# A change to a kernel

A Trainium2 kernel in Tile. Each change is traced through the code before it is run; then its result is given, and at the end why.

## The inputs

From the reference program:

~~~python
D_MODEL = 2048
BATCH = 1
SEQ = 256
DEPTH = 1
CTX_LEN = 256
GRID_W = 64
D_CONV = D_MODEL // 2
CONV_WIDTH = 31
CONV_PAD = (CONV_WIDTH - 1) // 2
D_HGRN = D_MODEL // 2
HGRN_HEAD_DIM = 128
HGRN_HEADS = D_HGRN // HGRN_HEAD_DIM
HGRN_CHUNK = 64
D_FF = 4 * D_MODEL
N_MOD = 6
EPS = 1e-6
D_IN = 5 * D_HGRN + 2 * D_CONV + 2 * D_MODEL
kernel_name = 'hybrid_conformer_hgrn2_diffusion_block'
_drawn_inputs = setup_inputs
def setup_inputs(seed: int = 0) -> dict:
    key = jax.random.key(seed)
    ks = jax.random.split(key, 24)
    f32 = jnp.float32
    def nrm(k, shape, scale):
        return jax.random.normal(k, shape, f32) * scale
    def gain(k, shape):
        return 1.0 + 0.05 * jax.random.normal(k, shape, f32)
    return {
        'x': nrm(ks[0], (BATCH, SEQ, D_MODEL), 1.0),
        'c': nrm(ks[1], (BATCH, D_MODEL), 1.0),
        'ctx': nrm(ks[2], (BATCH, CTX_LEN, D_MODEL), 1.0),
        'c_ctx': nrm(ks[3], (D_MODEL,), 1.0),
        'w_mod': nrm(ks[4], (DEPTH, D_MODEL, N_MOD * D_MODEL), 0.5 * D_MODEL ** -0.5),
        'b_mod': nrm(ks[5], (DEPTH, N_MOD * D_MODEL), 0.02),
        'norm_pre_mix': gain(ks[6], (DEPTH, D_MODEL)),
        'norm_post_mix': gain(ks[7], (DEPTH, D_MODEL)),
        'norm_pre_mlp': gain(ks[8], (DEPTH, D_MODEL)),
        'norm_post_mlp': gain(ks[9], (DEPTH, D_MODEL)),
        'w_in': nrm(ks[10], (DEPTH, D_MODEL, D_IN), D_MODEL ** -0.5),
        'conv_dw_w': nrm(ks[11], (DEPTH, CONV_WIDTH, D_CONV), CONV_WIDTH ** -0.5),
        'conv_dw_b': nrm(ks[12], (DEPTH, D_CONV), 0.02),
        'conv_ln_g': gain(ks[13], (DEPTH, D_CONV)),
        'conv_ln_b': nrm(ks[14], (DEPTH, D_CONV), 0.02),
        'conv_pw_w': nrm(ks[15], (DEPTH, D_CONV, D_MODEL), D_CONV ** -0.5),
        'hgrn_lb_logits': nrm(ks[16], (2, DEPTH + 1, D_HGRN), 0.5),
        'hgrn_norm_g': gain(ks[17], (DEPTH, D_HGRN)),
        'hgrn_out_w': nrm(ks[18], (DEPTH, D_HGRN, D_MODEL), D_HGRN ** -0.5),
        'w_out': nrm(ks[19], (DEPTH, D_MODEL, D_MODEL), D_MODEL ** -0.5),
        'mlp_w1': nrm(ks[20], (DEPTH, D_MODEL, D_FF), D_MODEL ** -0.5),
        'mlp_w2': nrm(ks[21], (DEPTH, D_FF, D_MODEL), D_FF ** -0.5),
    }
def setup_inputs(seed=0):
    import zlib
    import numpy as np
    out = dict(_drawn_inputs(seed))
    spreads = {}
    factors = {'ctx': 5.557,
     'c_ctx': 6.981,
     'norm_pre_mix': 3.022,
     'norm_post_mix': 3.584,
     'norm_pre_mlp': 3.554,
     'norm_post_mlp': 3.82,
     'conv_dw_b': 20.792,
     'conv_ln_g': 23.655,
     'conv_ln_b': 61.48,
     'hgrn_lb_logits': 6.371,
     'hgrn_norm_g': 5.442}
    for name, (base, spread) in spreads.items():
        noise = np.random.default_rng([zlib.crc32(name.encode()), seed]).standard_normal(out[name].shape)
        drawn = base * np.exp(spread * noise) if base else spread * noise
        out[name] = __import__('jax').numpy.asarray(drawn.astype(out[name].dtype))
    for name, factor in factors.items():
        out[name] = (out[name] * factor).astype(out[name].dtype)
    return out
~~~

## The kernel

This version passes the check below. Parts that the changes do not touch are left out, as marked.

~~~python
import collections
from contextlib import ExitStack
import numpy as np
import concourse.bass as bass
import concourse.tile as tile
from concourse import mybir
F32 = mybir.dt.float32
F32R = mybir.dt.float32r
I32 = mybir.dt.int32
U8 = mybir.dt.uint8
AF = mybir.ActivationFunctionType
ALU = mybir.AluOpType
P = 128
T = 256
D = 2048
KT = D // P
DH = 1024
NH = 8
CW = 31
PAD = 15
GW = 64
ROWS = T // GW
EPS = 1e-6
TW = 1024
PAGE = 1024
NPAGE = 30
AHEAD = 4
LAST = 3
FIRST = 3
END = 6
WARM = 28
PB = 4
LIVE = 3
RAWS = 5
KP = 12
WHOLE = 2
FETCH = 13
_PACK = [("c", 16), ("cc", 16), ("bmod", 96), ("g_pm", 16), ("g_pl", 16),
         ("dww", 8 * CW), ("dwb", 8), ("lng", 8), ("lnb", 8), ("lbl", 32), ("hng", 8), ("ident", 128)]
_OFF = {}
_o = 0
for _n, _w in _PACK:
    _OFF[_n] = (_o, _w)
    _o += _w
NPACK = _o
LEVELS = (1, 2, 4, 8, 16, 32)
class Stream:
    def __init__(self, kn):
        self.kn = kn
        self.items = []
        self.done = 0
        self.behind = []
        self.ready = collections.deque()
        self.raws = collections.deque()
        self.dma = None
    def add(self, ap, paged=False):
        self.items.append((ap, None, paged))
    def add_whole(self, ap, paged=False):
        self.items.append((ap, "whole", paged))
    def add_gemv(self, ap, fn):
        self.items.append((ap, fn, False))
    def fetch(self):
        ap, fn, paged = self.items[self.done + len(self.raws)]
        kn = self.kn
        if fn == "whole" and paged:
            raw = kn.page(F32, "rawpage")[:, :TW]
        else:
            raw = kn.wp.tile([P, TW], F32, name="raw", tag="raw", bufs=RAWS)
        with ExitStack() as after:
            if kn.queued is not None and self.dma is not None:
                after.enter_context(kn.tc.issue_after(self.dma.ins))
            self.dma = kn.nc.sync.dma_start(raw, ap)
        self.raws.append(raw)
    def fetch_to(self, n):
        while len(self.raws) < n:
            out = [fn == "whole" and paged for _, fn, paged in self.items[self.done:self.done + len(self.raws) + 1]]
            if out.count(False) > RAWS or out.count(True) > FETCH - RAWS:
                return
            self.fetch()
    def whole(self):
        self.fetch_to(1)
        self.done += 1
        return self.raws.popleft()
    def prepare(self, behind=()):
        self.fetch_to(1)
        ap, fn, paged = self.items[self.done]
# ... lines 87 to 96 left out
        else:
            hi = kn.wp.tile([P, TW], F32R, name="whi", tag="whi", bufs=AHEAD)
            lo = kn.wp.tile([P, TW], F32R, name="wlo", tag="wlo", bufs=AHEAD)
# ... lines 100 to 107 left out
        self.ready.append((hi, lo))
    def next(self, ahead=AHEAD):
        while len(self.ready) < ahead and self.done < len(self.items):
            self.prepare()
        while ahead > 1 and self.done < len(self.items) and self.items[self.done][1] is not None:
            self.prepare()
        return self.ready.popleft()
class Kernel:
    def __init__(self, ctx, tc, a, out):
# ... lines 117 to 120 left out
        self.wp = ctx.enter_context(tc.tile_pool(name="wp", bufs=1))
        self.pg = ctx.enter_context(tc.tile_pool(name="pg", bufs=1))
        self.sp = ctx.enter_context(tc.tile_pool(name="sp", bufs=1))
        self.cp = ctx.enter_context(tc.tile_pool(name="cp", bufs=1))
        self.dr = ctx.enter_context(tc.tile_pool(name="dr", bufs=1, space=bass.MemoryType.DRAM))
        self.ps = ctx.enter_context(tc.tile_pool(name="ps", bufs=1, space=bass.MemoryType.PSUM))
# ... lines 127 to 129 left out
        self.queued = None
    def push(self, gen):
        self.bg.append(gen)
        return gen
    def pump(self, us):
        self.credit = max(self.credit, min(self.credit + us, 2.5))
        for gen in list(self.bg)[:LIVE]:
            while self.credit > 0:
                try:
                    with self.tc.issue_after(self.los[-2].ins):
                        cost = next(gen)
                except StopIteration:
                    self.bg.remove(gen)
                    break
                if cost is None:
                    break
                self.credit -= abs(cost)
                if cost < 0:
                    break
    def finish(self, gen):
        while gen in self.bg:
            self.credit = 100.0
            self.pump(0.0)
        self.credit = 0.0
    def pe(self, fn, *args, **kw):
        with ExitStack() as after:
            if self.queued:
                after.enter_context(self.tc.issue_after(self.queued[-1]))
            ins = fn(*args, **kw)
        if self.queued is not None:
            self.queued.append(ins.ins)
        return ins
    def page(self, dt, name):
        return self.pg.tile([P, PAGE], dt, name=name, tag="page", bufs=NPAGE)
    def bank(self):
        return self.ps.tile([P, 512], F32, name="bank", tag="bank", bufs=8)
    def small(self, n, name):
        if n <= T:
            return self.sp.tile([P, T], F32, name=name, tag="t1", bufs=7)[:, :n]
        if n <= 512:
            return self.sp.tile([P, 512], F32, name=name, tag="t2", bufs=5)[:, :n]
        return self.page(F32, name)[:, :n]
    def at(self, pages, b, n=1):
        return pages[b // PB][:, (b % PB) * T:(b % PB + n) * T]
    def pages(self, n, dt, name):
        return [self.page(dt, f"{name}{j}") for j in range(n)]
    def parts(self, n, name):
        pages = [self.page(F32R, f"{name}{j}") for j in range(n // 2)]
        return [pages[b // 2][:, (b % 2) * 512:(b % 2 + 1) * 512] for b in range(n)]
    def operand(self, parts):
        return lambda k: (parts[k][:, :T], parts[k][:, T:], parts[k])
    def split_parts(self, src, parts, b, n):
        for j in range(n):
            self.split(src[:, j * T:(j + 1) * T], parts[b + j][:, :T], parts[b + j][:, T:])
    def total(self, acc, out):
        t = self.small(T, "terms")
        self.nc.scalar.copy(out=t, in_=acc[:, T:])
        self.nc.vector.tensor_tensor(out, acc[:, :T], t, op=ALU.add)
    def totals(self, accs, out):
        for j, acc in enumerate(accs):
            self.total(acc, out[:, j * T:(j + 1) * T])
        return out
    def split(self, src, hi, lo):
        return self.nc.scalar.activation(out=hi, in_=src, func=AF.Copy), self.nc.vector.tensor_tensor(lo, src, hi.bitcast(F32), op=ALU.subtract)
    def mm3(self, out, w, x, first, last):
        mm = self.nc.tensor.matmul
        self.pe(mm, out, w[0], x[0], start=first, stop=False)
        self.pe(mm, out, w[0], x[1], start=False, stop=False)
        self.pe(mm, out, w[1], x[0], start=False, stop=last)
    def mm2(self, bank, w, x, ks, nk):
        nc = self.nc
        cut = lambda i: slice(i * P, (i + 1) * P)
        for i, k in enumerate(ks):
            nc.tensor.matmul(bank, w[0][:, cut(i)], x(k)[2], start=(k == 0), stop=False)
        for i, k in enumerate(ks):
            nc.tensor.matmul(bank[:, T:], w[1][:, cut(i)], x(k)[0], start=False, stop=(k == nk - 1))
    def mm3r(self, out, x, w, first, last):
        mm = self.nc.tensor.matmul
        self.pe(mm, out, x[0], w[0], start=first, stop=False)
        self.pe(mm, out, x[0], w[1], start=False, stop=False)
        self.pe(mm, out, x[1], w[0], start=False, stop=last)
    def blocks(self, n, x, nk, evac, us, group=2, first=0):
        for b0 in range(first, first + n, group):
            accs = []
            for j in range(group):
                accs.append(self.bank())
                for h in range(nk // 8):
                    hi, lo = self.stream.next()
                    self.mm2(accs[j], (hi, lo), x, range(8 * h, 8 * h + 8), nk)
                    if h < nk // 8 - 1 or j < group - 1:
                        self.pump(us)
            evac(b0, accs)
            self.pump(us)
    def tokens(self, x, evac, us, end=False, nk=KT, groups=2, pairs=False, pre=None, halves=False, begin=None, turnwise=False):
        order = [(tb, j) for j in range(2) for tb in range(2)] if pairs else [(tb, j) for tb in range(2) for j in range(2)]
        def banks(g):
            accs = [self.bank() for _ in range(4)]
            def part(w, k, tb, j):
                xh, xl = x(k)[:2]
                t, c = slice(tb * P, (tb + 1) * P), slice(j * 512, (j + 1) * 512)
                self.mm3r(accs[2 * tb + j], (xh[:, t], xl[:, t]), (w[0][:, c], w[1][:, c]), k == 0, k == (nk - END if end and g == groups - 1 and halves and (tb, j) == order[-1] else nk) - 1)
            return accs, part
        ahead = nk // 2 if turnwise else 0
        begun = []
        for g in range(groups if ahead else 0):
            begun.append(banks(g))
            for k in range(ahead):
                if pre is not None:
                    pre(g, k)
                w = self.stream.next(AHEAD)
                for tb, j in order:
                    begun[g][1](w, k, tb, j)
                self.pump(us)
        for g in range(groups):
            last = end and g == groups - 1
            n = nk - (END if last else LAST)
            accs, part = begun[g] if ahead else banks(g)
            for k in range(ahead, n):
                if pre is not None:
                    pre(g, k)
                w = self.stream.next(AHEAD)
                for tb, j in order:
                    part(w, k, tb, j)
                self.pump(us)
            ws = [self.stream.next(min(AHEAD, nk - k) if last else AHEAD) for k in range(n, nk)]
            if last and begin is not None:
                next(begin)
                for tb, j in order[:3]:
                    for k, w in enumerate(ws):
                        part(w, n + k, tb, j)
                for tb, j in order[:3]:
                    evac(tb, 2 * g + j, accs[2 * tb + j])
                self.queued = []
                for k, w in enumerate(ws):
                    if k == END - 1:
                        next(begin)
                    part(w, n + k, 1, 1)
                next(begin)
# ... lines 268 to 287 left out
            self.pump(us)
    def cut(self, pages, tb, c):
        return pages[2 * tb + c // 2][:, (c % 2) * 512:(c % 2 + 1) * 512]
    def squares(self, out, src):
        junk = self.small(src.shape[-1], "junk")
        self.nc.scalar.activation(out=junk, in_=src, func=AF.Square, accum_out=out)
    def squares2(self, out, src):
        junk = self.small(512, "junk")
        h = src.shape[-1] // 2
        self.nc.scalar.activation(out=junk[:, :h], in_=src[:, :h], func=AF.Square, accum_out=out[:, 0:1])
        s = src[:, h:]
        self.nc.vector.scalar_tensor_tensor(junk[:, h:], s, 1.0, s, op0=ALU.mult, op1=ALU.mult, accum_out=out[:, 1:2])
    def rstd_tok(self, parts):
        r = self.cp.tile([P, 1], F32, name="rtok", tag="rtok", bufs=4)
        self.summed = self.nc.vector.tensor_reduce(r, parts, axis=mybir.AxisListType.X, op=ALU.add)
        return r, *self.rstd(r, r, 1.0 / D)
    def rstd(self, ms, out, scale):
        nc = self.nc
        sqrt = nc.scalar.activation(out=out, in_=ms, func=AF.Sqrt, scale=scale, bias=self.eps)
        return sqrt, nc.vector.reciprocal(out=out, in_=out)
    def run(self):
        nc, a = self.nc, self.a
        pack = self.cp.tile([P, NPACK], F32, name="pack")
# ... lines 311 to 314 left out
        self.mean = self.cp.tile([P, P], F32, name="mean")
        nc.vector.memset(self.mean, 1.0 / DH)
        self.ones_r = self.cp.tile([P, P], F32R, name="ones_r")
        nc.scalar.activation(out=self.ones_r, in_=self.mean, func=AF.Copy, scale=float(DH))
        self.eps = self.cp.tile([P, 1], F32, name="eps")
        nc.vector.memset(self.eps, EPS)
        self.vp = []
        self.modv = self.cp.tile([P, 2 * KT], F32, name="modv")
        self.dot = self.cp.tile([P, 64], F32, name="dot")
# ... lines 324 to 327 left out
        sc = self.cp.tile([P, 32], F32, name="silu_c")
# ... lines 329 to 333 left out
        self.lb = self.cp.tile([P, 16], F32, name="lb")
        self.lbm = self.cp.tile([P, 16], F32, name="lbm")
        mx = self.cp.tile([P, 16], F32, name="lb_mx")
        e2 = self.cp.tile([P, 32], F32, name="lb_e")
# ... lines 338 to 347 left out
        st = self.stream = Stream(self)
# ... lines 349 to 368 left out
        for i in range(2):
            for h in range(2):
                for k in range(KT):
                    gq.append((a["wm1"][(i * KT + k) * 2 + h], lambda raw, i=i, k=k, h=h: self.gemv(raw, i, k, h)))
        def gemv(n):
            for _ in range(n):
                if gq:
                    st.add_gemv(*gq.popleft())
        def w_in(b):
            for h in range(2):
                st.add(a["wi1"][2 * b + h])
        for j in range(9, 16):
            st.add(a["wi0"][j])
            gemv(2)
        for b in range(16, 24):
            w_in(b)
            gemv(1 + (b < 18))
        for h in range(1, 8):
            w_in(h)
            gemv(2)
            w_in(8 + h)
            gemv(2)
        for b in range(32):
            st.add(a["wi2"][b])
            gemv(b % 8 in (1, 4, 6))
        for b in range(80):
            st.add(a["wi2"][2 * KT + b])
            gemv(b > 45 and b % 6 == 0 or b < 16 and b % 3 == 1)
        for nm in ("who", "wpw"):
            for b in range(16):
                st.add(a[nm][b])
                gemv(b % 8 in (1, 4, 6))
        for b in range(32):
            st.add(a["wo"][b], paged=32 - END <= b < 32 - LAST)
            gemv(b % 2 and len(gq) > 2 * KT)
        assert len(gq) == 2 * KT
        def w1(q):
            for b in range(32):
                st.add(a["w1"][q * 32 + b], paged=q == 0 and 0 < b < FIRST)
                if b % 6 == 5:
                    gemv(1)
        def w2(q):
            for b in range(32):
                st.add(a["w2"][q * 32 + (b // 8 % 2 * 2 + b // 16) * 8 + b % 8], paged=q == 3 and 32 - END <= b < 32 - LAST)
                if b % 6 == 5:
                    gemv(1)
        for q in range(4):
            w1(q)
            w2(q)
        assert not gq
        bc = lambda r, n: r.rearrange("p (o t) -> p o t", o=1).broadcast_to([P, n, T])
        xt = [self.pages(4, F32, "x") for i in range(2)]
        xT = self.pages(8, F32, "xT")
        hp, hparts = [], [[], []]
        r4 = self.cp.tile([P, 4], F32, name="r4")
        first = self.cp.tile([P, 1], F32, name="first")
        ssq0 = self.cp.tile([P, 8], F32, name="ssq0")
# ... lines 426 to 434 left out
                self.pe(nc.tensor.transpose, out=ps[:, n * P:(n + 1) * P], in_=sc[:, i * KT + k:i * KT + k + 1].broadcast_to([P, P]), identity=v["ident"])
            nc.scalar.copy(out=srow[:, i * 512:(i + 1) * 512], in_=ps)
        st.fetch_to(FETCH)
        def block(k):
            return xT[k // 2][:, k % 2 * 512:(k % 2 + 1) * 512]
# ... lines 440 to 455 left out
                                self.pe(nc.tensor.transpose, out=ps[:, j * T + tb * P:j * T + (tb + 1) * P], in_=xt[i][2 * tb + h][:, o:o + P], identity=v["ident"])
# ... lines 457 to 471 left out
                    self.pe(nc.tensor.transpose, out=ps[:, o:o + P], in_=r4[:, 2 * i + tb:2 * i + tb + 1].broadcast_to([P, P]), identity=v["ident"])
            nc.vector.tensor_copy(rrow, ps)
        def normed(k, *behind):
            x = block(k)
            with ExitStack() as after:
                for ins in behind:
                    after.enter_context(self.tc.issue_after(ins.ins))
                self.last3 = nc.vector.tensor_tensor(x, x, rrow, op=ALU.mult)
        def hx(i):
            return self.operand(hparts[i])
        A = self.cp.tile([P, 2 * KT], F32, name="A")
        Av = A.rearrange("p (i k) -> p i k", i=2)
        B = self.cp.tile([P, 2 * KT], F32, name="B")
# ... lines 485 to 487 left out
        def both(k):
            pg = hp[k].rearrange("p (i s t) -> p s i t", i=2, s=2)
            return pg[:, 0], pg[:, 1]
        fq = collections.deque()
        bias1 = self.cp.tile([P, KT], F32, name="bias1")
# ... lines 493 to 506 left out
        def gates(accs):
            e = self.page(F32, "fg")
            for d, acc in enumerate(accs):
                o = e[:, 2 * d * T:2 * (d + 1) * T]
                if d:
                    o = bass.AP(o.tensor, o.offset + T, [o.ap[0], [-T, 2], [1, T]])
                    acc = acc.rearrange("p (i t) -> p i t", i=2)
                nc.scalar.activation(out=o, in_=acc, func=AF.Sigmoid)
            return e
        forget = forget()
        def modulate(k, ps, part):
            row = self.small(T, "row")
            with ExitStack() as after:
# ... lines 520 to 525 left out
                self.pe(nc.tensor.transpose, out=pt[:, j * P:(j + 1) * P], in_=row[:, j * P:(j + 1) * P], identity=v["ident"])
# ... lines 527 to 555 left out
        def sums(k, *behind):
            if k < WHOLE:
                return None
            part = self.cp.tile([P, 4], F32, name="part", tag="part", bufs=2)
# ... lines 560 to 571 left out
        def parts(q, *behind, lo=()):
            st.behind = [behind]
            st.prepare(lo)
            q.append(st.ready.popleft())
# ... lines 576 to 578 left out
        part = sums(0)
# ... lines 580 to 621 left out
        for _ in values:
            pass
        for _ in forget:
            pass
        self.queued = None
        masks = self.cp.tile([P, 6 * 64], U8, name="masks")
# ... lines 628 to 634 left out
        for _ in self.values(1, hx, st.next, vb):
            pass
        self.qp = self.pages(2, F32, "q")
        def ev_q(b, accs):
            acc = self.totals(accs, self.small(512, "sum"))
            sg = self.small(512, "sg")
            nc.scalar.activation(out=sg, in_=acc, func=AF.Sigmoid)
            nc.vector.scalar_tensor_tensor(self.at(self.qp, b, 2), acc, P ** -0.5, sg, op0=ALU.mult, op1=ALU.mult)
        self.blocks(8, hlat, KT, ev_q, 1.2)
        self.on = []
        self.osq = self.cp.tile([P, 2 * NH], F32, name="osq")
# ... lines 646 to 665 left out
        def ev_cg(tb, c, acc):
            nc.scalar.activation(out=cgp[tb][:, c * 512:(c + 1) * 512], in_=acc, func=AF.Sigmoid)
        def ev_cv(tb, c, acc):
            s = cgp[tb][:, c * 512:(c + 1) * 512]
            nc.vector.tensor_tensor(s, acc, s, op=ALU.mult)
        self.tokens(hlat, ev_cg, 1.1, groups=1)
        self.tokens(hlat, ev_cv, 1.1, groups=1)
        self.rp, self.cv = hparts[1][:NH], hparts[1][NH:]
        conv = self.push(self.conv(cgp))
        self.sg = self.pages(2, F32, "silu_g")
        def ev_g(tb, c, acc):
            s = self.sg[tb][:, c * 512:(c + 1) * 512]
            nc.scalar.activation(out=s, in_=acc, func=AF.Sigmoid)
            nc.vector.tensor_tensor(s, acc, s, op=ALU.mult)
        self.tokens(hlat, ev_g, 1.3, groups=1)
        for j in (1, 0):
            heads.append(self.readout(j))
            self.bg.appendleft(heads[-1])
        gp = [[None] * 4, [None] * 4]
        def ev_gate(i):
            def ev(tb, c, acc):
                if c % 2 == 0:
                    gp[i][2 * tb + c // 2] = self.page(F32, "gate")
                nc.scalar.activation(out=self.cut(gp[i], tb, c), in_=acc, func=AF.Sigmoid)
            return ev
        self.tokens(hlat, ev_gate(0), 1.3)
        self.tokens(hlat, ev_gate(1), 1.3)
        for g in heads:
            self.finish(g)
        def ev_ho(tb, c, acc):
            y = self.cut(gp[1], tb, c)
            nc.vector.tensor_tensor(y, acc, y, op=ALU.mult)
        self.tokens(self.operand(self.rp), ev_ho, 1.3, nk=8)
        self.finish(conv)
        zh, zl = self.pages(4, F32R, "zh"), self.pages(4, F32R, "zl")
        def ev_pw(tb, c, acc):
            z, y = self.cut(gp[0], tb, c), self.cut(gp[1], tb, c)
            nc.vector.tensor_tensor(z, acc, z, op=ALU.mult)
            nc.vector.tensor_tensor(z, z, y, op=ALU.add)
        def turn_z():
            for k in range(0, KT, 2):
                ps = self.bank()
                for j in range(2):
                    o = (k + j) % 8 * P
                    for tb in range(2):
                        nc.tensor.transpose(out=ps[:, j * T + tb * P:j * T + (tb + 1) * P], in_=gp[0][2 * tb + k // 8][:, o:o + P], identity=v["ident"])
                self.split(ps, self.at(zh, k, 2), self.at(zl, k, 2))
                yield
        zturn = turn_z()
        def pre_pw(g, k):
            for _ in range(2 * (g == 1 and k > 2)):
                next(zturn)
        def pre_wo(g, k):
            if g == 0 and 2 < k < 7:
                next(zturn)
            if g == 0 and 7 < k < 12:
                j = k - 8
                with self.tc.issue_after(self.los[-1].ins):
                    nc.gpsimd.dma_start(xr[j][:, :TW], a["x"][(j // 2) * P:(j // 2 + 1) * P, (j % 2) * TW:(j % 2 + 1) * TW])
        self.tokens(self.operand(self.cv), ev_pw, 1.3, nk=8, pairs=True, pre=pre_pw)
        xr = self.pages(4, F32, "xr")
        yp = self.pages(4, F32, "y")
        mv = self.modv.rearrange("p (i k) -> p i k", k=KT)
        ssq = self.cp.tile([P, 9], F32, name="ssq")
        def gain_row(i, c):
            self.finish(self.grow_gen[i, c // 2])
            return self.grow[i, c // 2][:, (c % 2) * 512:(c % 2 + 1) * 512]
        ssq2 = self.cp.tile([P, 4], F32, name="ssq2")
        sx, sxy, syy = (self.cp.tile([P, n], F32, name=f"s{n}{m}") for m, n in enumerate((4, 4, 5)))
        A2 = self.cp.tile([P, KT], F32, name="A2")
        def gained(tb, c, acc):
            nc.vector.tensor_tensor(self.cut(yp, tb, c), acc, gain_row(0, c), op=ALU.mult)
        less, more = (self.cp.tile([P, 1], F32, name=f"sxx{n}") for n in range(2))
        def square(out, src):
            nc.vector.scalar_tensor_tensor(self.small(src.shape[-1], "junk"), src, 1.0, src, op0=ALU.mult, op1=ALU.mult, accum_out=out)
        def ev_wo(tb, c, acc):
            x, y, q = self.cut(xr, tb, c), self.cut(yp, tb, c), ssq[:, 4 * tb + c:4 * tb + c + 1]
            if (tb, c) == (1, 3):
                self.last4 = ev_last(x, y, q, acc)
                return
            self.squares(q, acc)
            if (tb, c) == (0, 0):
                nc.scalar.activation(out=first, in_=ssq[:, 0:1], func=AF.Sqrt)
            if c < 3:
                gained(tb, c, acc)
                if tb:
                    with ExitStack() as after:
                        if c == 2:
                            after.enter_context(self.tc.issue_after(self.scaled.ins))
                        dotted = dot(x, y, c)
                        if c == 2:
                            after.enter_context(self.tc.issue_after(dotted.ins))
                            self.scale(1)
                    self.squares(syy[:, c:c + 1], y)
                if (tb, c) == (1, 0):
                    for i in range(4):
                        self.squares(sx[:, i:i + 1], self.cut(xr, 1, i))
                    txx = total(sx)[0]
                    nc.vector.tensor_scalar(out=less, in0=txx, scalar1=-1.0, scalar2=None, op0=ALU.mult)
                    nc.vector.tensor_scalar(out=more, in0=txx, scalar1=1.0 / D, scalar2=EPS, op0=ALU.mult, op1=ALU.add)
                return
            nc.vector.scalar_tensor_tensor(A2, mv[:, 1], 1.0, v["g_pl"], op0=ALU.add, op1=ALU.mult)
            r = self.rstd_tok(ssq[:, 0:4])[0]
            with self.tc.issue_after(self.summed.ins):
                gained(tb, c, acc)
            for i in range(4):
                x1 = self.cut(xr, tb, i)
                nc.vector.scalar_tensor_tensor(x1, self.cut(yp, tb, i), r, x1, op0=ALU.mult, op1=ALU.add)
                self.squares(ssq2[:, i:i + 1], x1)
            r = self.rstd_tok(ssq2)[0]
            self.scaled = scale(0, 0, r)
            self.scale = lambda i: scale(0, i, r)
        def dot(x, y, c):
            return nc.vector.scalar_tensor_tensor(self.small(512, "junk"), y, 2.0, x, op0=ALU.mult, op1=ALU.mult, accum_out=sxy[:, c:c + 1])
        def scale(tb, i, r, s=slice(0, 512)):
            return nc.vector.tensor_scalar(out=self.cut(yp, tb, i)[:, s], in0=self.cut(xr, tb, i)[:, s], scalar1=r, scalar2=None, op0=ALU.mult)
        def total(parts):
            out = self.cp.tile([P, 1], F32, name="total", tag="total", bufs=4)
            return out, nc.vector.tensor_reduce(out, parts, axis=mybir.AxisListType.X, op=ALU.add)
        def ev_last(x, y, q, acc):
# ... lines 786 to 796 left out
            t, u = (self.cp.tile([P, 1], F32, name=f"u{n}") for n in range(2))
# ... lines 798 to 800 left out
            r2 = self.cp.tile([P, 1], F32, name="r2")
            nc.scalar.activation(out=r2, in_=u, func=AF.Sqrt, scale=1.0 / D, bias=more)
            nc.vector.reciprocal(out=r2, in_=r2)
            d2, d12 = (self.small(P, f"diag{n}") for n in range(2))
            made = [nc.scalar.activation(out=d2, in_=v["ident"], func=AF.Copy, scale=r2),
                    nc.vector.tensor_scalar(out=d12, in0=v["ident"], scalar1=r, scalar2=r2, op0=ALU.mult, op1=ALU.mult)]
            self.diags = d2, d12
            def add(i, s, scaled=True):
                x1 = self.cut(xr, 1, i)[:, s]
                nc.vector.scalar_tensor_tensor(x1, self.cut(yp, 1, i)[:, s], r, x1, op0=ALU.mult, op1=ALU.add)
                return scaled and scale(1, i, r2, s)
            with self.tc.issue_after(made[1].ins):
                self.made = add(0, slice(T, 512))
            self.add = add
            yield made
        zx = lambda k: (self.at(zh, k), self.at(zl, k))
        h2 = self.parts(KT, "h2")
        h2x = self.operand(h2)
        y2 = self.pages(4, F32, "y2")
        hid = {}
        begun = self.first_up(yp, xr, A2, mv[:, 0], h2)
        self.tokens(zx, ev_wo, 1.4, end=True, pre=pre_wo, begin=begun)
        turns = {0: [self.push(self.turn_hidden(hid, 0, self.hidden))]}
        def up(q):
            def ev(tb, c, acc):
                if c % 2 == 0:
                    self.hidden[tb] = self.page(F32, "turned")
                r = self.small(512, "relu")
                nc.scalar.activation(out=r, in_=acc, func=AF.Relu)
                sq = self.small(512, "rsq")
                nc.scalar.activation(out=sq, in_=r, func=AF.Square)
                self.turn_blocks(self.hidden[tb], c % 2, sq)
                if (tb, c % 2) == (1, 1):
                    turns.setdefault(q, []).append(self.push(self.turn_hidden(hid, q, list(self.hidden))))
            self.hidden = [None, None]
            self.tokens(h2x, ev, 1.4, groups=2 if q else 1)
            self.finish(turns[q][0])
        def gained2(yp, tb, c, s=slice(0, 512)):
            nc.vector.tensor_tensor(self.cut(yp, tb, c)[:, s], self.cut(y2, tb, c)[:, s], gain_row(1, c)[:, s], op=ALU.mult)
        def down(q):
            uh_, ul_ = hid[q]
            def pre(g, k):
                if (g, k) == (1, 6):
                    self.finish(turns[q][1])
            def ev(tb, c, acc):
                y = self.cut(y2, tb, c)
                if q == 0:
                    nc.scalar.copy(out=y, in_=acc)
                    return
                end = (tb, c) == (1, 3) and q == 3
                nc.vector.tensor_tensor(y, acc[0] if end else acc, y, op=ALU.add)
                if q < 3:
                    return
                if not end:
                    self.squares(ssq[:, 4 * tb + c:4 * tb + c + 1], y)
                    gained2(yp, tb, c)
                else:
                    for h in range(2):
                        s, o = slice(h * T, (h + 1) * T), ssq[:, 7 + h:8 + h]
                        nc.vector.tensor_tensor(y[:, s], acc[1 + h], y[:, s], op=ALU.add)
                        if h == 0:
                            self.squares(o, y[:, s])
                            gained2(yp, tb, c, s)
                        else:
                            nc.vector.scalar_tensor_tensor(self.small(T, "junk"), y[:, s], 1.0, y[:, s], op0=ALU.mult, op1=ALU.mult, accum_out=o)
                if c < 3:
                    return
                r = self.rstd_tok(ssq[:, 4 * tb:4 + 5 * tb])[0]
                if end:
                    with self.tc.issue_after(self.summed.ins):
                        gained2(yp, tb, c, s)
                for i in range(4):
                    x1, o = self.cut(xr, tb, i), self.out[tb * P:(tb + 1) * P, i * 512:(i + 1) * 512]
                    if end and i == 0:
                        halves = [(self.bank()[:, :T], slice(h * T, (h + 1) * T)) for h in range(2)]
                        for ps, s in halves:
                            nc.tensor.matmul(ps, v["ident"], x1[:, s], start=True, stop=False)
                        self.warm(10)
                        diag = self.small(P, "diag")
                        nc.scalar.activation(out=diag, in_=v["ident"], func=AF.Copy, scale=r)
                        for ps, s in halves:
                            nc.tensor.matmul(ps, diag, self.cut(yp, tb, i)[:, s], start=False, stop=True)
                        for ps, s in halves:
                            nc.scalar.copy(out=x1[:, s], in_=ps)
                            nc.scalar.dma_start(o[:, s], x1[:, s])
                        continue
                    for s in (slice(0, T), slice(T, 512)) if end and i in (1, 3) else (slice(0, 512),):
                        nc.vector.scalar_tensor_tensor(x1[:, s], self.cut(yp, tb, i)[:, s], r, x1[:, s], op0=ALU.mult, op1=ALU.add)
                        nc.sync.dma_start(o[:, s], x1[:, s])
            yp = self.pages(4, F32, "gained") if q == 3 else None
            self.tokens(lambda k: (self.at(uh_, k), self.at(ul_, k)), ev, 1.4, end=q == 3, halves=q == 3, pre=pre, turnwise=True)
        for q in range(4):
            up(q)
            down(q)
    def first_up(self, y, x, A, B, h2):
        nc, st = self.nc, self.stream
        ident = self.v["ident"]
        cols = lambda k: (A[:, k:k + 1], B[:, k:k + 1])
        toks = [slice(0, P), slice(P, T)]
        ws = {}
        def load(k, *behind, lo=()):
            st.behind = [behind] if behind else []
            st.prepare(lo)
            ws[k] = st.ready.popleft()
        def put(o, k, tb):
            return self.pe(nc.tensor.transpose, out=o, in_=y[2 * tb + k // 8][:, k % 8 * P:(k % 8 + 1) * P], identity=ident)
        def high(k, tb, ps):
            a, b = cols(k)
            return nc.scalar.activation(out=h2[k][:, toks[tb]], in_=ps, func=AF.Identity, scale=a, bias=b)
        def low(k, tb, t):
            return nc.vector.tensor_tensor(h2[k][:, T:][:, toks[tb]], t, h2[k][:, toks[tb]].bitcast(F32), op=ALU.subtract)
        def full(ps, k):
            a, b = cols(k)
            t = self.small(ps.shape[-1], "turned")
            return t, nc.scalar.activation(out=t, in_=ps, func=AF.Identity, scale=a, bias=b)
        def mm(k, tb, j, term):
            x_, w_ = ((0, 0), (0, 1), (1, 0))[term]
            self.pe(nc.tensor.matmul, accs[tb][j], h2[k][:, x_ * T:(x_ + 1) * T][:, toks[tb]], ws[k][w_][:, j * 512:(j + 1) * 512],
                    start=(k == 0 and term == 0), stop=(k == KT - 1 and term == 2))
        def row(k, tb, terms=(0, 1, 2)):
            for j in range(2):
                for term in terms:
                    mm(k, tb, j, term)
# ... lines 924 to 930 left out
        accs = [[self.bank() for j in range(2)] for tb in range(2)]
# ... lines 932 to 988 left out
        load(FIRST, last, lo=[moved])
# ... lines 990 to 1015 left out
        for tb in range(2):
# ... lines 1017 to 1022 left out
    def split_at(self, src, parts, t):
        return self.split(src, parts[:, t], parts[:, T:][:, t])
    def turn_blocks(self, page, j, src):
        out = page[:, :TW].rearrange("p (j b r) -> p b j r", j=4, b=8)[:, 4 * j:4 * j + 4]
        self.nc.vector.transpose(out=out, in_=src.rearrange("p (b j r) -> p b j r", b=4, j=4))
    def turn_hidden(self, hid, q, pages):
        nc = self.nc
        parts = hid.setdefault(q, ([], []))
        back = []
        for tb in range(2):
            back.append(self.swapped(pages[tb]))
        for _ in range(10):
            yield None
        new = [[self.page(F32R, f"hid{n}") for i in range(2)] for n in "hl"]
        for p, pages in zip(parts, new):
            p.extend(pages)
        for tb in range(2):
            for n in range(2):
                src = back[tb].rearrange("p (i b r) -> p b i r", i=4, b=8)[:, PB * n:PB * n + PB]
                hi, lo = (pages[n][:, :TW].rearrange("p (b t i r) -> p b t i r", b=PB, t=2, i=4)[:, :, tb] for pages in new)
                with self.tc.issue_after(self.his[-1].ins):
                    self.split(src, hi, lo)
            yield 1.4
    def warm(self, n=WARM):
        ps = self.bank()
        for _ in range(n):
            self.pe(self.nc.tensor.matmul, ps[:, :P], self.ones_r, self.ones_r, start=True, stop=True)
    def swapped(self, page):
        return self.brought(self.sent(page))
    def sent(self, page):
        there = self.dr.tile([P, TW], F32, name="there", tag="there", bufs=4)
        self.nc.gpsimd.dma_start(there, page[:, :TW])
        return there
    def brought(self, there):
        back = self.page(F32, "back")[:, :TW]
        for j in range(4):
            self.nc.gpsimd.dma_start(back[32 * j:32 * j + 32].rearrange("c (i f) -> c i f", i=4),
                                     there[:, j * T:(j + 1) * T].rearrange("(i c) f -> c i f", i=4))
        return back
    def gemv(self, raw, i, k, h):
        nc = self.nc
        if k == 0:
            self.accv = self.page(F32, "gacc")
        acc = self.accv[:, :TW]
        s = self.sc[:, k:k + 1]
        if k == 0:
            nc.vector.tensor_scalar(out=acc, in0=raw, scalar1=s, scalar2=None, op0=ALU.mult)
        else:
            nc.vector.scalar_tensor_tensor(acc, raw, s, acc, op0=ALU.mult, op1=ALU.add)
        if k == KT - 1:
            gen = self.gain_row(acc, i, h)
            self.bg.appendleft(gen)
            self.grow_gen[i, h] = gen
    def dots(self, raw, j, b):
        nc = self.nc
        if b == 0:
            self.srow = self.silu_row()
        if (j, b) == (0, 20):
            self.load_row(1)
        nc.vector.scalar_tensor_tensor(raw, raw, 1.0, self.srow, op0=ALU.mult, op1=ALU.mult, accum_out=self.dot[:, 32 * j + b:32 * j + b + 1])
        if (j, b) == (1, 31):
            o = 3 * KT
            nc.vector.tensor_tensor(self.dot[:, 0:32], self.dot[:, 0:32], self.dot[:, 32:64], op=ALU.add)
            nc.vector.tensor_tensor(self.modv, self.dot[:, 0:32], self.v["bmod"][:, o:o + 32], op=ALU.add)
    def load_row(self, j):
        self.crow = self.page(F32, "silu_row")[:, :TW]
        with self.tc.issue_after(self.stream.dma.ins):
            self.nc.sync.dma_start(self.crow, self.a["crow"][j:j + 1, :].partition_broadcast(P))
    def silu_row(self):
        nc = self.nc
        row = self.crow
        for i in range(2):
            s = row[:, i * 512:(i + 1) * 512]
            t = self.small(512, "sig")
            nc.scalar.activation(out=t, in_=s, func=AF.Sigmoid)
            nc.vector.tensor_tensor(s, s, t, op=ALU.mult)
        return row
    def gain_row(self, acc, i, h):
        nc = self.nc
        r = 2 * i + h
        two = self.cp.tile([P, 32], F32, name="gsum", tag="gsum", bufs=1)
        bg = self.cp.tile([32, 64], F32, name="gbias", tag="gbias", bufs=1)
        for n, nm in enumerate(("bgain", "gain")):
# ... lines 1106 to 1115 left out
        there = self.dr.tile([P, 32], F32, name="gsums", tag="gsums", bufs=2)
        nc.gpsimd.dma_start(there, two[:, 0:32])
        back = self.cp.tile([32, 4 * 32], F32, name="gback", tag="gback", bufs=1)
        nc.gpsimd.dma_start(back.rearrange("i (b n) -> i b n", b=4), there.rearrange("(b i) n -> i b n", b=4))
        for _ in range(5 if (i, h) == (0, 1) else 9):
            yield None
        whole = self.cp.tile([32, 32], F32, name="gwhole", tag="gwhole", bufs=1)
# ... lines 1123 to 1127 left out
        line = self.dr.tile([1, TW], F32, name="gline", tag="gline", bufs=2)
# ... lines 1129 to 1131 left out
        for _ in range(5):
            yield None
    def values(self, ch, hx, tiles, begun=None):
        nc = self.nc
        accs = [self.bank() for _ in range(4)]
# ... lines 1137 to 1143 left out
                def small_terms(o, t, xl):
                    self.pe(nc.tensor.matmul, o, xl[:, t], hi[:, s], start=False, stop=last)
# ... lines 1146 to 1166 left out
        pages = self.pages(2, F32, "v1")
# ... lines 1168 to 1180 left out
    def head(self, h, e, vp):
        nc = self.nc
        ev = e[:, :TW].rearrange("p (i t) -> p i t", t=T)
# ... lines 1184 to 1190 left out
        x6 = self.sp.tile([P, 6 * T], F32, name="x6", tag="x6", bufs=2)
# ... lines 1192 to 1202 left out
        near2 = near.rearrange("p (b t) -> p b t", b=2)
        def halves(o, step, n, m):
            return bass.AP(x6.tensor, x6.offset + o, [x6.ap[0], [2 * m, n // (2 * m)], [step + m, 2], [1, m]])
        def side(name, o, step, m, t=None):
            t = self.small(T, name) if t is None else t
            nc.scalar.copy(out=t.rearrange("p (n s m) -> p n s m", s=2, m=m), in_=halves(o, step, T, m))
            return t
        def decay(m):
            lo = x6[:, 0:3 * T].rearrange("p (n w) -> p n w", w=2 * m)[:, :, 0:m]
            hi = x6[:, 3 * T:6 * T].rearrange("p (n w) -> p n w", w=2 * m)[:, :, m:2 * m]
            d = e[:, 0:4 * T].rearrange("p (n w) -> p n w", w=2 * m)
            nb = 3 * T // (2 * m)
            no = T // (2 * m)
            nc.vector.tensor_tensor(lo, lo, d[:, 0:nb, m:m + 1].broadcast_to([P, nb, m]), op=ALU.mult)
            nc.vector.tensor_tensor(hi, hi, d[:, no:no + nb, 0:1].broadcast_to([P, nb, m]), op=ALU.mult)
            if m < 128:
                nc.vector.tensor_tensor(d[:, :, 0:1], d[:, :, 0:1], d[:, :, m:m + 1], op=ALU.mult)
# ... lines 1220 to 1261 left out
        ends = self.cp.tile([P, 4], F32, name="ends", tag="ends", bufs=3)
# ... lines 1263 to 1268 left out
        there = self.dr.tile([P, 6 * P], F32, name="kthere", tag="kthere", bufs=2)
# ... lines 1270 to 1283 left out
        for _ in range(7):
            yield None
        c = (h % 4) * P
        ps, near = self.bank(), self.bank()
        for o, b, i, tb in ((ps[:, 0:P], 0, 1, 0), (ps[:, P:2 * P], 1, 1, 1), (ps[:, 2 * P:3 * P], 4, 1, 0), (ps[:, 3 * P:4 * P], 5, 1, 1),
                            (near[:, 0:P], 2, 0, 0), (near[:, P:2 * P], 3, 0, 1)):
            nc.tensor.matmul(o, kt[b], vp[i][:, tb * 512 + c:tb * 512 + c + P], start=True, stop=True)
        st = self.small(512, "state")
# ... lines 1292 to 1300 left out
        for tb in range(2):
# ... lines 1302 to 1310 left out
        for tb in range(2):
# ... lines 1312 to 1332 left out
        for _ in range(8):
# ... lines 1334 to 1341 left out
    def conv(self, ut):
# ... lines 1343 to 1345 left out
        RW = GW + 2 * PAD
# ... lines 1347 to 1352 left out
        for tb in range(2):
# ... lines 1354 to 1359 left out
        for tb in range(2):
# ... lines 1361 to 1364 left out
        for _ in range(8):
# ... lines 1366 to 1389 left out
        def sums(src, both):
            nc.vector.tensor_tensor(both[:, :TW], src[0][:, :TW], src[1][:, :TW], op=ALU.add)
            nc.vector.tensor_tensor(both[:, :512], both[:, :512], both[:, 512:TW], op=ALU.add)
            red = self.small(T, "lnred")
            nc.vector.tensor_tensor(red, both[:, :T], both[:, T:512], op=ALU.add)
            return red
        def mean(red):
            m = self.bank()
            nc.tensor.matmul(m[:, :T], self.mean, red, start=True, stop=True)
            return m
# ... lines 1400 to 1434 left out
_IN = [("pack", (P, NPACK), F32), ("x", (T, D), F32), ("ctx", (T, D), F32), ("bgain", (4, TW), F32), ("gain", (4, TW), F32), ("masks", (P, 6 * 64), I32),
       ("wms", (WHOLE * KT // 4, P, TW), F32), ("wm0", ((KT - WHOLE) * KP // 4, P, TW), F32), ("wmd", (KT - WHOLE, P, TW), F32), ("crow", (2, TW), F32), ("wmt", (64, P, TW), F32), ("wm1", (64, P, TW), F32), ("wi0", (16, P, TW), F32), ("wf0", (4, P, TW), F32), ("wi1", (48, P, TW), F32),
       ("wi2", (112, P, TW), F32),        ("wpw", (16, P, TW), F32), ("who", (16, P, TW), F32), ("wo", (32, P, TW), F32), ("w1", (128, P, TW), F32), ("w2", (128, P, TW), F32)]
def _masks():
    s, t = np.arange(P)[:, None] % 64, np.arange(64)[None, :]
    out = []
    for m in LEVELS:
        out.append((s // (2 * m) == t // (2 * m)) & (s // m != t // m))
    return np.concatenate([o.astype(np.int32) for o in out], axis=1)
def kernel(x, c, ctx, c_ctx, w_mod, b_mod, norm_pre_mix, norm_post_mix, norm_pre_mlp, norm_post_mlp,
# ... lines 1445 to 1450 left out
    def cb(w):
        w = f(w)
        kt, n = w.shape[0] // P, w.shape[1] // P
        return w.reshape(kt // 8, 8, P, n, P).transpose(3, 0, 2, 1, 4).reshape(-1, P, TW)
    def rows(w):
        n = w.shape[0] // P
        return w.reshape(n, P, 2, TW).transpose(2, 0, 1, 3).reshape(-1, P, TW)
    def row(w):
        w = f(w)
        return w.reshape(8, 2, P, w.shape[1] // 512, 512).transpose(3, 0, 2, 1, 4).reshape(-1, P, TW)
    def by_block(w):
        n = w.shape[0] // P
        return w.reshape(n // 4, 4, P, 2, KT, P)[:, :, :, ::-1].transpose(4, 0, 2, 1, 3, 5).reshape(-1, P, TW)
# ... lines 1464 to 1496 left out
    a = {n: nc.dram_tensor(n, s, dt, kind="ExternalInput").ap() for n, s, dt in _IN}
    out = nc.dram_tensor("out", (T, D), F32, kind="ExternalOutput").ap()
# ... lines 1499 to 1504 left out
~~~

## The check

Each version is built for the chip and then run in the instruction-level simulator with its race detector on. The run must end, and the outputs must be finite and agree with the reference within bounds. A version can fail by a data race, a semaphore race, a deadlock, NaN or inf, wrong values, a read of memory that it has not written, or a refusal by the build. The simulator fills memory that was never written with NaN and refuses most reads of bytes that still belong to an earlier tile. Tile gives a tile its slot at its first write; tiles of one tag take their slots in the order in which the code first writes them, while other ready work may be reordered; a deadlock over slots is found when the kernel is built. The race detector takes semaphore waits and drains, with what follows from them, as order. Queue order serves between TensorE's matmuls and transposes, except in the row-tile case below; on another engine it does not order a compute instruction's write after an earlier compute instruction's read, whatever the distance. It also counts as data races, when nothing orders them, two engines on one PSUM bank and 32-partition quadrant, reads included; two matmuls from different row tiles of one tiling mode into one bank and quadrant; and two Pool instructions in which different Q7 cores both read or both write the same 16 partitions, the cores being counted from each operand's start partition. A wait on an engine's compute instruction covers its earlier compute instructions. Most reads of SBUF or PSUM bytes last written under another tensor's name are refused, padding included.

## Change 1, to the kernel above

~~~diff
--- before.py
+++ after.py
@@ -34,6 +34,7 @@
 RAWS = 5
 KP = 12
 WHOLE = 2
+WO_AHEAD = (8, 5)
 FETCH = 13
 _PACK = [("c", 16), ("cc", 16), ("bmod", 96), ("g_pm", 16), ("g_pl", 16),
          ("dww", 8 * CW), ("dwb", 8), ("lng", 8), ("lnb", 8), ("lbl", 32), ("hng", 8), ("ident", 128)]
@@ -220,7 +221,7 @@
                         self.pump(us)
             evac(b0, accs)
             self.pump(us)
-    def tokens(self, x, evac, us, end=False, nk=KT, groups=2, pairs=False, pre=None, halves=False, begin=None, turnwise=False):
+    def tokens(self, x, evac, us, end=False, nk=KT, groups=2, pairs=False, pre=None, halves=False, begin=None, ahead=(0, 0)):
         order = [(tb, j) for j in range(2) for tb in range(2)] if pairs else [(tb, j) for tb in range(2) for j in range(2)]
         def banks(g):
             accs = [self.bank() for _ in range(4)]
@@ -229,11 +230,10 @@
                 t, c = slice(tb * P, (tb + 1) * P), slice(j * 512, (j + 1) * 512)
                 self.mm3r(accs[2 * tb + j], (xh[:, t], xl[:, t]), (w[0][:, c], w[1][:, c]), k == 0, k == (nk - END if end and g == groups - 1 and halves and (tb, j) == order[-1] else nk) - 1)
             return accs, part
-        ahead = nk // 2 if turnwise else 0
         begun = []
-        for g in range(groups if ahead else 0):
+        for g in range(groups if ahead[0] else 0):
             begun.append(banks(g))
-            for k in range(ahead):
+            for k in range(ahead[g]):
                 if pre is not None:
                     pre(g, k)
                 w = self.stream.next(AHEAD)
@@ -243,8 +243,8 @@
         for g in range(groups):
             last = end and g == groups - 1
             n = nk - (END if last else LAST)
-            accs, part = begun[g] if ahead else banks(g)
-            for k in range(ahead, n):
+            accs, part = begun[g] if begun else banks(g)
+            for k in range(ahead[g], n):
                 if pre is not None:
                     pre(g, k)
                 w = self.stream.next(AHEAD)
@@ -394,12 +394,14 @@
         for b in range(80):
             st.add(a["wi2"][2 * KT + b])
             gemv(b > 45 and b % 6 == 0 or b < 16 and b % 3 == 1)
-        for nm in ("who", "wpw"):
-            for b in range(16):
-                st.add(a[nm][b])
-                gemv(b % 8 in (1, 4, 6))
-        for b in range(32):
-            st.add(a["wo"][b], paged=32 - END <= b < 32 - LAST)
+        for g in range(2):
+            for nm in ("who", "wpw"):
+                for b in range(8):
+                    st.add(a[nm][8 * g + b])
+                    gemv(b in (1, 4, 6))
+        order = [(g, k) for first, last in (((0, 0), WO_AHEAD), (WO_AHEAD, (KT, KT))) for g in range(2) for k in range(first[g], last[g])]
+        for b, (g, k) in enumerate(order):
+            st.add(a["wo"][KT * g + k], paged=32 - END <= b < 32 - LAST)
             gemv(b % 2 and len(gq) > 2 * KT)
         assert len(gq) == 2 * KT
         def w1(q):
@@ -695,34 +697,32 @@
         def ev_ho(tb, c, acc):
             y = self.cut(gp[1], tb, c)
             nc.vector.tensor_tensor(y, acc, y, op=ALU.mult)
-        self.tokens(self.operand(self.rp), ev_ho, 1.3, nk=8)
-        self.finish(conv)
-        zh, zl = self.pages(4, F32R, "zh"), self.pages(4, F32R, "zl")
+        zparts, zturns, flips = {}, [], [None, None]
         def ev_pw(tb, c, acc):
             z, y = self.cut(gp[0], tb, c), self.cut(gp[1], tb, c)
             nc.vector.tensor_tensor(z, acc, z, op=ALU.mult)
             nc.vector.tensor_tensor(z, z, y, op=ALU.add)
-        def turn_z():
-            for k in range(0, KT, 2):
-                ps = self.bank()
-                for j in range(2):
-                    o = (k + j) % 8 * P
-                    for tb in range(2):
-                        nc.tensor.transpose(out=ps[:, j * T + tb * P:j * T + (tb + 1) * P], in_=gp[0][2 * tb + k // 8][:, o:o + P], identity=v["ident"])
-                self.split(ps, self.at(zh, k, 2), self.at(zl, k, 2))
-                yield
-        zturn = turn_z()
-        def pre_pw(g, k):
-            for _ in range(2 * (g == 1 and k > 2)):
-                next(zturn)
+            if c % 2 == 0:
+                flips[tb] = self.page(F32, "zflip")
+            self.turn_blocks(flips[tb], c % 2, z)
+            if (tb, c % 2) == (1, 1):
+                zturns.append(self.push(self.turn_hidden(zparts, 0, list(flips))))
+        def at_group(g, ev):
+            return lambda tb, c, acc: ev(tb, 2 * g + c, acc)
+        for g in range(2):
+            self.tokens(self.operand(self.rp), at_group(g, ev_ho), 1.3, nk=8, groups=1)
+            if g == 0:
+                self.finish(conv)
+            self.tokens(self.operand(self.cv), at_group(g, ev_pw), 1.3, nk=8, groups=1, pairs=True)
+        self.finish(zturns[0])
         def pre_wo(g, k):
-            if g == 0 and 2 < k < 7:
-                next(zturn)
-            if g == 0 and 7 < k < 12:
-                j = k - 8
+            if (g, k) == (0, KT // 2):
+                self.finish(zturns[1])
+            if g == 1 and k < 4:
                 with self.tc.issue_after(self.los[-1].ins):
-                    nc.gpsimd.dma_start(xr[j][:, :TW], a["x"][(j // 2) * P:(j // 2 + 1) * P, (j % 2) * TW:(j % 2 + 1) * TW])
-        self.tokens(self.operand(self.cv), ev_pw, 1.3, nk=8, pairs=True, pre=pre_pw)
+                    nc.gpsimd.dma_start(xr[k][:, :TW], a["x"][(k // 2) * P:(k // 2 + 1) * P, (k % 2) * TW:(k % 2 + 1) * TW])
+            if g == 0 and k > 11:
+                self.squares(sx[:, k - 12:k - 11], self.cut(xr, 1, k - 12))
         xr = self.pages(4, F32, "xr")
         yp = self.pages(4, F32, "y")
         mv = self.modv.rearrange("p (i k) -> p i k", k=KT)
@@ -758,8 +758,6 @@
                             self.scale(1)
                     self.squares(syy[:, c:c + 1], y)
                 if (tb, c) == (1, 0):
-                    for i in range(4):
-                        self.squares(sx[:, i:i + 1], self.cut(xr, 1, i))
                     txx = total(sx)[0]
                     nc.vector.tensor_scalar(out=less, in0=txx, scalar1=-1.0, scalar2=None, op0=ALU.mult)
                     nc.vector.tensor_scalar(out=more, in0=txx, scalar1=1.0 / D, scalar2=EPS, op0=ALU.mult, op1=ALU.add)
@@ -813,13 +811,13 @@
                 self.made = add(0, slice(T, 512))
             self.add = add
             yield made
-        zx = lambda k: (self.at(zh, k), self.at(zl, k))
+        zx = lambda k: tuple(self.at(pages, k) for pages in zparts[0])
         h2 = self.parts(KT, "h2")
         h2x = self.operand(h2)
         y2 = self.pages(4, F32, "y2")
         hid = {}
         begun = self.first_up(yp, xr, A2, mv[:, 0], h2)
-        self.tokens(zx, ev_wo, 1.4, end=True, pre=pre_wo, begin=begun)
+        self.tokens(zx, ev_wo, 1.4, end=True, pre=pre_wo, begin=begun, ahead=WO_AHEAD)
         turns = {0: [self.push(self.turn_hidden(hid, 0, self.hidden))]}
         def up(q):
             def ev(tb, c, acc):
@@ -888,7 +886,7 @@
                         nc.vector.scalar_tensor_tensor(x1[:, s], self.cut(yp, tb, i)[:, s], r, x1[:, s], op0=ALU.mult, op1=ALU.add)
                         nc.sync.dma_start(o[:, s], x1[:, s])
             yp = self.pages(4, F32, "gained") if q == 3 else None
-            self.tokens(lambda k: (self.at(uh_, k), self.at(ul_, k)), ev, 1.4, end=q == 3, halves=q == 3, pre=pre, turnwise=True)
+            self.tokens(lambda k: (self.at(uh_, k), self.at(ul_, k)), ev, 1.4, end=q == 3, halves=q == 3, pre=pre, ahead=(KT // 2, KT // 2))
         for q in range(4):
             up(q)
             down(q)
~~~

### Trace

1. Hunks in order.
- A new constant `WO_AHEAD = (8, 5)`.
- `tokens` replaces `turnwise` by a tuple `ahead`, giving a per-group number of k blocks run before group 0 resumes. It touches PSUM tag `bank`, 4 banks per group.
- The stream order of `who`/`wpw` becomes group by group, and `wo` is listed from `order`. It touches tags `raw`, `whi`, `wlo` and the paged flags.
- The PE transposes of z through `turn_z` give way to `turn_blocks` plus `turn_hidden`. This touches tag `page` (`zflip`, `back`, `hid*`) and DRAM tag `there`.
- The ho and pw products alternate by group.
- `pre_wo` finishes `zturns[1]`, loads `xr` at g == 1, k < 4, and squares `xr` into `sx` at g == 0, k > 11.
- `ev_wo` loses the four-trip loop that filled `sx`.
- `zx` reads `zparts[0]`; the `wo` call gets `ahead=WO_AHEAD`; `down` gets `(8, 8)`.

2. Does `ahead` index correctly? The default is `(0, 0)`, so `groups if ahead[0] else 0` is 0 and `begun` stays empty. `ahead[g]` has g at most 1. For `down`, (8, 8) equals the earlier `nk // 2` twice. For `wo`, `begun` holds both groups, and the runs are g=0 k 0..7, g=1 k 0..4, g=0 k 8..12 plus tail 13..15, then g=1 k 5..9 plus tail 10..15. Closed by `begun[g] if begun else banks(g)`.

3. Does the stream match? `order` gives (0,0..7), (1,0..4), (0,8..15), (1,5..15): 8+5+8+11 = 32 items, each `a["wo"][16*g + k]`. Consumption in step 2 is the same sequence. Paged positions 26, 27, 28 are g=1, k = 10, 11, 12, the first three of the last six. For `who` and `wpw`, index 8g+b is consumed as who g0, wpw g0, who g1, wpw g1, which is the loop's order. Each block of eight carries three gemv items as before, so `len(gq) == 2 * KT` keeps its count at the assertion. Matching.

4. Are z's blocks right, and written before they are read? `ev_pw` with `pairs=True` follows (0,0), (1,0), (0,1), (1,1). `c` is 2g+c, so `c % 2 == 0` creates `flips[tb]` before the odd half, and (1,1) pushes `turn_hidden(zparts, 0, list(flips))`. The push of group 0 yields two hi and two lo pages, blocks 0..7 at PB = 4 per page. Group 1 extends the same lists with blocks 8..15. `self.finish(zturns[0])` precedes `tokens`, and k < 8 reads only pages 0 and 1. At (0, 8) `finish(zturns[1])` runs before part(…, 8, …) calls `x(8)`. `zx` returns (hi, lo) by `self.at`. The layout is the one used for `hid` in `down`. This closes on `if (g, k) == (0, KT // 2)`.

5. Could banks deadlock? Both groups take 8 of 8 banks from the eager part until group 0 is evacuated. `finish(zturns[1])` runs inside that span. `turn_hidden` uses `sent`, `brought` and `split` on pages only, with no bank. The gain generators pumped there are partly left out; nothing printed shows them taking a bank, and no finding is drawn.

6. Are the ho/pw dependencies kept? `ev_ho` of group g writes `gp[1]` columns 2g+c, and `ev_pw` of group g reads those. `finish(conv)` comes after group 0's ho and before the first read of `self.cv`. Heads are finished earlier, so `self.rp` is complete. Fine.

7. Page slots: in code order at group 1's pw evacuation there are at most `gp` 8, the pages behind `cv` 8 (those of `rp` are last read in group 1's ho), `zparts` of group 0 4, flips 2, and a few gain pages: below 30. `xr` takes slots at (1, 0..3), when group 1's turning may still hold 2 flips, 2 back and 4 new pages, with `gp` done. The exact total cannot be formed because producers are left out. DRAM tag `there` is declared with `bufs=4`, and each turn makes two such tiles.

8. Is `xr` loaded before it is squared? DMAs for j = 0..3 are issued at (1,0)..(1,3), in the eager loop. The first square is at g=0, k=12, later in code, and reads `cut(xr, 1, 0)`, which is page 2, loaded at (1,2). The names `xr` and `sx` are closure variables assigned before the `wo` call. That read is fine.

9. Which trips of `pre_wo` reach `k > 11`? For g=0, `last` is False, so `n = nk - LAST` = 16 - 3 = 13. The loop `for k in range(ahead[g], n)` calls `pre` for k = 8, 9, 10, 11, 12. The remaining k = 13, 14, 15 are fetched by `ws = [self.stream.next(...) for k in range(n, nk)]`, without `pre`. So the condition holds only at k=12, which writes `sx[:, 0:1]`. Columns 1, 2, 3 would need k = 13, 14, 15.

10. Could the left-out tail, lines 268 to 287, call `pre` for those k? The passing version decides it. There `pre_pw` does two `next(zturn)` for each g=1, k > 2. With nk = 8 the main loop stops at n = 5, giving k = 3, 4 and four nexts. `pre_wo` adds four at k = 3..6, and `turn_z` yields exactly 8 times. Had the tail called `pre` for k = 5, 6, 7, ten nexts would occur in pw alone, and the ninth would raise StopIteration. So the tail has no `pre`, and the diff leaves it unchanged.

11. Who else writes `sx` before its read? `sx` is a `cp` tile of 4 columns. The removed loop `for i in range(4): self.squares(sx[:, i:i + 1], ...)` was its writer. At (tb, c) == (1, 0), `txx = total(sx)[0]` does `tensor_reduce` over all four columns. `ev_last` is left out but runs at (1,3), after that. Columns 1..3 are therefore read with nothing ever written there: bytes 4..15 of each partition hold the simulator's NaN. The sum goes to `less` and `more`, and `more` is the bias of the Sqrt for `r2`, which scales tokens 128..255, so NaN would also spread to the output if the read itself were let through.

12. Weighing: stream order, z blocks and the `xr` loads close. The fault in steps 9 to 11 is certain on every schedule, because it is a matter of which trips are traced. Slots and banks remain only possible concerns. The forecast is a read of never-written `sx` columns, with its NaN as the nearest alternative label.

Verdict before the run: it reads memory that it has not written, or goes out of bounds (chance of passing: 3 in 100).

### Result

The version read memory that it had not written, or went out of bounds.

~~~text
RuntimeError: Attempt to read data for sbuf tensor s40_7429 (id: 1163) accessed memory that's partially uninitialized
~~~

## Trying a fix

Step 9 found it. In `s40_7429` the `s40` is `f"s{n}{m}"` with n=4, m=0, so the tensor is `sx`; 7429 and id 1163 only identify it. Four squares are needed in the calls at k = 9 to 12, after the `xr` loads.

~~~diff
--- before.py
+++ after.py
@@ -722,6 +722,6 @@
                 with self.tc.issue_after(self.los[-1].ins):
                     nc.gpsimd.dma_start(xr[k][:, :TW], a["x"][(k // 2) * P:(k // 2 + 1) * P, (k % 2) * TW:(k % 2 + 1) * TW])
-            if g == 0 and k > 11:
-                self.squares(sx[:, k - 12:k - 11], self.cut(xr, 1, k - 12))
+            if g == 0 and k > 8:
+                self.squares(sx[:, k - 9:k - 8], self.cut(xr, 1, k - 9))
         xr = self.pages(4, F32, "xr")
         yp = self.pages(4, F32, "y")
~~~

The resumed group 0 calls `pre_wo` at k = 8 to 12, so k = 9 to 12 write columns 0 to 3 once each, after the loads of `xr` pages 2 and 3 at (1,2) and (1,3). The squares take no bank and one rotating `junk` slot each. The build already placed all pages. A later fault in the new z turning or in left-out code could still have been hidden, but a pass is likely. Chance of passing: 87 in 100.

The patched version passed the check.

The run confirms that k = 9 to 12 fill all four columns of `sx` and that the build places the patched version; the patched version was not run on a chip. The patch cures the fault and keeps the change's early squares. It gives up only the later start: the squares begin at k = 9, one per trip. The trips k = 9 to 12 are not the only ones that serve: by the printed code the calls at k = 8 to 11 also come after the `xr` loads, and the loop in `ev_wo` could be put back, which would take back the early squares. Neither was run.

## Why change 1 failed

The rule comes from the check: a version fails by "a read of memory that it has not written", so every column that a reduction reads needs a writer that is really traced. Before the change, the loop `for i in range(4)` in `ev_wo` filled the four columns of `sx` directly before `total(sx)`, whatever trips `tokens` handed to `pre`.

By the code a chip would be harmed too: leftover bytes enter `txx`, then `more`, the bias in `r2`, so the scaling of tokens 128 to 255 is wrong (not run).

The trace in hindsight. The forecast was right, with the right cause. Step 9 decided it by listing the trips of the resumed group 0 that reach `pre`: k = 8 to 12, hence one square. Step 10's count of the yields of `turn_z` and step 11's four columns hold.

Step 5 rested on left-out gain code and step 7 on page producers that are not printed. The patched version keeps the same banks and pages, so its pass settles both doubts for the build and simulator, along with the stream order of step 3 and the z blocks of step 4.

To carry over. When writes move from a full loop into a per-iteration hook, list the iterations for which the hook is really called, leaving out any tail that does not call it, and match them against everything that is read later.
